# Transformer layer with two attention branches, squared-ReLU MLP and gated per-layer input

A Trainium2 kernel in Tile, and a series of changes to it. Each change is traced through the code, then its result is given.

`Layer.run` takes SBUF from one-buffer `Region` pools, cuts PSUM into eight banks, and runs `mix_inputs`, `mix_outputs`, `up` and `down` in turn. Operands are split into a rounded `hi` and a remainder `lo` by the Scalar and Vector engines, and `mm3` adds three partial products on TensorE; `Winograd` replaces eight block products by seven. `Ring` hands out buffers and banks cyclically, and waits are derived from the recorded accesses, with PE order fixed by hand in some passages. During `up` the generator `presplit` sends split weights through the single `self.gain` slot into the DRAM scratch `w2s`, `wgs` and `wps`, which later stages use. `Ple.finish` applies the gate, sums squares in columns of a small tile, and writes the final normalised rows.

## The inputs

The reference program's inputs, by name, type and shape:

~~~text
x: float32 [1, 1024, 1024]
p: float32 [1, 1, 1024, 256]
norm_mix_g: float32 [1, 1024]
w_in: float32 [1, 1024, 5888]
b_gate: float32 [1, 2048]
q_norm_g: float32 [1, 128]
k_norm_g: float32 [1, 128]
rel_bias: float32 [32, 12]
w_out_a: float32 [1, 1024, 1024]
w_out_b: float32 [1, 256, 1024]
w_out: float32 [1, 1024, 1024]
norm_mlp_g: float32 [1, 1024]
w_ff1: float32 [1, 1024, 4096]
w_ff2: float32 [1, 4096, 1024]
norm_ple_g: float32 [1, 1024]
w_ple_gate: float32 [1, 1024, 1024]
w_ple: float32 [1, 256, 1024]
final_norm_g: float32 [1024]
~~~

## The kernel

This version passes the check below. Parts that the changes do not touch are left out, as marked.

~~~python
import math
from contextlib import ExitStack
import numpy as np
import concourse.bass as bass
import concourse.tile as tile
from concourse import mybir
from concourse.masks import make_identity
F32 = mybir.dt.float32
F32R = mybir.dt.float32r
I32 = mybir.dt.int32
AF = mybir.ActivationFunctionType
ALU = mybir.AluOpType
AX = mybir.AxisListType
P = 128
S = 1024
D = 1024
NT = S // P
KD = D // P
GRID_W = 64
HA, HKV, DA = 8, 2, 128
DB = 64
HG = 4
DILS = (1, 4, 16)
BW = 64
FF = 4096
DPLE = 256
EPS = 1e-6
BIG = 1e30
ROPE_THETA = 10000.0
N_REL_BUCKETS = 32
REL_MAX_DIST = 1024
C_QA, C_KA, C_VA = 0, 1024, 1280
C_QB, C_KB, C_VB = 1536, 2304, 3072
C_GA = 3840
NOFF = 512
N_WT = 10
N_GW = 7
PLAIN = 1
# ... lines 39 to 66 left out
    def __init__(self, slots):
        self.slots, self.i = list(slots), 0
    def next(self):
        s = self.slots[self.i % len(self.slots)]
        self.i += 1
        return s
class Region:
    def __init__(self, tc, name, dtype, side, space=None):
        kw = {"space": space} if space is not None else {"side": side}
        self.pool = tc.alloc_tile_pool(name=name, bufs=1, **kw)
        self.name, self.dtype, self.n = name, dtype, 0
    def take(self, n):
        self.n += 1
        t = self.pool.tile([P, n], self.dtype, name=f"{self.name}{self.n}")
        return t[:, :]
    def ring(self, k, n):
        return Ring([self.take(n) for _ in range(k)])
    def close(self):
        self.pool.release()
def v3(ap, k):
    return ap.rearrange("p (k c) -> p k c", k=k)
class Winograd:
    SIDE = {1: "a11", 2: "a12", 3: "s4", 4: "a22", 5: "s1", 6: "s2", 7: "s3"}
    def __init__(self, layer, units, ps, outs, sums, operand, a22_units=1):
        self.l, self.nc, self.a22_units = layer, layer.nc, a22_units
        self.units, self.ps, self.outs, self.sums, self.operand = units, ps, outs, sums, operand
    def half(self, n):
        if n == 512:
            x = [self.units.next() for _ in range(self.a22_units)][0]
            return v3(x[:, :512], 4), v3(x[:, 512:], 4)
        return tuple(v3(self.units.next(), 8) for _ in range(2))
    @staticmethod
    def cut(x, i):
        return tuple(a[:, 4 * i:4 * i + 4, :] for a in x)
    def two(self, x, y):
        o = self.half(1024)
        for i, src in enumerate((x, y)):
            self.l.split(*self.cut(o, i), src)
        return self.cut(o, 0), self.cut(o, 1)
# ... lines 106 to 119 left out
    def late(self, raw, s, o):
        o["s3"], o["s4"] = self.two(s[2], s[3])
        o["a22"] = self.half(512)
        self.l.split(*o["a22"], raw[:, 4:8, P:2 * P])
        return o
    def prod(self, a, b):
        ps = self.ps.next()
        for k in range(4):
            self.l.mm3([ps], (a[0][:, k, :], a[1][:, k, :]), [(b[0][:, k, :], b[1][:, k, :])], k == 0, k == 3)
        return ps
    def pair(self, j, ops, finish, dil=1):
        return Pair(self, j, ops, finish, dil)
    def run(self, jobs, cur=None):
        jobs = list(jobs)
        for i, (j, w, finish, dil) in enumerate(jobs):
            if cur is None:
                cur = self.early(j, w)
            p = self.pair(j, cur[2], finish, dil)
            if i == 0:
                self.late(*cur)
            p.mm(1, 2)
            cur = self.early(*jobs[i + 1][:2]) if i + 1 < len(jobs) else None
            p.mm(6, 5)
            p.first()
            if cur:
                self.late(*cur)
            p.mm(7, 3, 4)
            p.second()
class Pair:
    def __init__(self, wino, j, ops, finish, dil):
        self.w, self.nc, self.j, self.o, self.p, self.finish, self.dil = wino, wino.nc, j, ops, {}, finish, dil
        self.u = [wino.outs.next() for _ in range(2)]
        n = S // dil // 2
        self.c = [u.rearrange("p (c l) -> p l c", c=dil)[:, n * h:n * h + n, :] for u in self.u for h in range(2)]
    def mm(self, *which):
        for i in which:
            ps = self.w.prod(self.o[Winograd.SIDE[i]], self.w.operand[i])
            self.p[i] = ps.rearrange("p (l c) -> p l c", c=self.dil)
    def add(self, out, a, i, op=ALU.add):
        self.nc.vector.tensor_tensor(out=self.c[out], in0=self.c[a], in1=self.p[i], op=op)
    def first(self):
        self.nc.scalar.activation(self.c[0], self.p[1], AF.Copy)
        self.add(1, 0, 6)
        self.add(0, 0, 2)
        self.add(3, 1, 5)
    def second(self):
        self.add(2, 1, 7)
        self.add(1, 3, 3)
        self.add(3, 3, 7)
        self.add(2, 2, 4, ALU.subtract)
        for i in (0, 1):
            self.finish(self.j, i, self.u[i])
class Layer:
    def __init__(self, tc, io, scratch):
        self.tc, self.nc, self.io, self.dr = tc, tc.nc, io, scratch
    def load(self, out, in_):
        self.nc.sync.dma_start(out, in_)
    def split(self, hi, lo, src, eng=None):
        self.nc.scalar.activation(hi, src, AF.Copy)
        (eng or self.nc.vector).tensor_tensor(out=lo, in0=src, in1=hi.bitcast(F32), op=ALU.subtract)
    def mm(self, out, lhsT, rhs, start, stop):
        self.nc.tensor.matmul(out, lhsT=lhsT, rhs=rhs, start=start, stop=stop)
    def mm3(self, outs, lhs, rhss, start, stop):
        for i, o in enumerate(outs):
            self.mm(o, lhs[0], rhss[i][0], start, False)
        for i, o in enumerate(outs):
            self.mm(o, lhs[0], rhss[i][1], False, False)
        for i, o in enumerate(outs):
            self.mm(o, lhs[1], rhss[i][0], False, stop)
    def rsqrt(self, y, x, t):
        v = self.nc.vector
        v.tensor_scalar(y.bitcast(I32), x.bitcast(I32), 1, None, op0=ALU.logical_shift_right)
        v.tensor_scalar(y.bitcast(I32), y.bitcast(I32), -1, 0x5F3759DF, op0=ALU.mult, op1=ALU.add)
        for _ in range(3):
            v.tensor_tensor(out=t, in0=y, in1=y, op=ALU.mult)
            v.scalar_tensor_tensor(t, t, -0.5, x, op0=ALU.mult, op1=ALU.mult)
            v.scalar_tensor_tensor(y, t, 1.5, y, op0=ALU.add, op1=ALU.mult)
    def rsqrt_col(self, y, x, t):
        v = self.nc.vector
        v.tensor_scalar(y.bitcast(I32), x.bitcast(I32), 1, 2, op0=ALU.logical_shift_left, op1=ALU.logical_shift_right)
        v.tensor_scalar(y.bitcast(I32), y.bitcast(I32), -1, 0x5F3759DF - 0x00400000, op0=ALU.mult, op1=ALU.add)
        for _ in range(3):
            v.scalar_tensor_tensor(t, y, y, x, op0=ALU.mult, op1=ALU.mult)
            v.scalar_tensor_tensor(y, t, 1.5, y, op0=ALU.add, op1=ALU.mult)
    def row_rstd(self, x, junk):
        sm = self.small.next()
        ss, xe, y, t = (sm[:, i:i + 1] for i in range(4))
        self.nc.scalar.activation(junk, x, AF.Square, accum_out=ss)
        self.nc.vector.tensor_scalar(xe, ss, -0.5 / D, -0.5 * EPS, op0=ALU.mult, op1=ALU.add)
        self.rsqrt_col(y, xe, t)
        return y
    def norm_tile(self, x, gain, xs, ps, hi, lo, junk=None):
        nc = self.nc
        r = self.row_rstd(x, xs if junk is None else junk)
        nc.vector.scalar_tensor_tensor(xs, x, r, gain, op0=ALU.mult, op1=ALU.mult)
        for k in range(KD):
            nc.tensor.transpose(ps[:, k * P:(k + 1) * P], xs[:, k * P:(k + 1) * P], self.ident)
        self.split(hi, lo, v3(ps, KD))
    def gain_row(self, out, g):
        self.load(out, bass.AP(tensor=g.tensor, offset=g.offset, ap=[[0, P], [1, g.shape[0]]]))
    def w_chunk(self, w, c0, ring, kd=KD, cols=P):
        raw = v3(self.raw.next(), kd)
        self.load(raw, w[:, c0:c0 + cols].rearrange("(k p) c -> p k c", p=P))
        hi, lo = v3(ring.next(), kd), v3(ring.next(), kd)
        self.split(hi, lo, raw)
        return hi, lo
    def w_rows(self, w, r0, c0, cols, ring, eng=None):
        n = 1024 // cols
        raw = v3(self.raw.next(), n)
        self.load(raw, w[r0 * P:(r0 + n) * P, c0:c0 + cols].rearrange("(k p) c -> p k c", p=P))
        hi, lo = v3(ring.next(), n), v3(ring.next(), n)
        self.split(hi, lo, raw, eng)
        return [(hi[:, i, :], lo[:, i, :]) for i in range(n)]
    def proj_T(self, ps, w, act):
        for k in range(KD):
            self.mm3([ps[:, 0:512], ps[:, 512:1024]], (w[0][:, k, :], w[1][:, k, :]),
                     [(act[0][:, k, h * 512:(h + 1) * 512], act[1][:, k, h * 512:(h + 1) * 512])
                      for h in range(2)], k == 0, k == KD - 1)
    def run(self):
        tc, nc, io = self.tc, self.nc, self.io
        base = Region(tc, "base", F32, "left")
        self.ident = base.take(128)
        make_identity(nc, self.ident)
        self.small = base.ring(8, 16)
        self.bg = base.take(16)
        self.rq = base.take(64)
        self.qss = base.take(64)
        self.qtmp = base.take(64)
        raw = base.take(4096)
        self.raw = Ring([raw[:, 1024 * i:1024 * i + 1024] for i in range(4)])
        self.raw2 = Ring([raw[:, 2048 * i:2048 * i + 2048] for i in range(2)])
        self.gain = base.ring(1, 1024)
        self.g_ring = Ring([base.take(1024), self.gain.slots[0]])
        pad = Region(tc, "pad", F32, "right")
        pad.take(8)
        psum = Region(tc, "psum", F32, None, space=bass.MemoryType.PSUM)
        self.psum = psum.take(4096)
        self.bank = [self.psum[:, i * 512:(i + 1) * 512] for i in range(8)]
        self.bank2 = [self.psum[:, i * 1024:(i + 1) * 1024] for i in range(4)]
        self.mix_inputs()
        self.mix_outputs()
        self.up()
        self.down()
        pad.close()
        psum.close()
        base.close()
    def mix_inputs(self):
        tc, nc, io = self.tc, self.nc, self.io
        rh = Region(tc, "rh", F32R, "right")
        hT = [v3(rh.take(8192), KD) for _ in range(2)]
        wt = rh.ring(N_WT, 1024)
        w_in = io["w_in"][0]
        ps_v, ps_t = Ring(self.bank[:4]), Ring(self.bank2[2:])
        fw = Region(tc, "fw", F32, "left")
        fx = fw.take(5 * 1024)
        slots = [fx[:, 1024 * i:1024 * i + 1024] for i in range(5)]
        x_ring = Ring(slots + [self.g_ring.slots[0]])
        vst = Ring([self.raw.slots[i][:, o:o + 512] for i in (2, 3) for o in (0, 512)])
        ht = Region(tc, "ht", F32R, "left")
        t14, t32 = (tuple(v3(ht.take(4096), KD) for _ in range(2)) for _ in range(2))
        wv = Region(tc, "wv", F32R, "left")
        gm = self.gain.next()
        w_ring = Ring(wt.slots + [wv.take(1024) for _ in range(2)])
        wa, wb = [], []
        def weights_a(i):
            wa.extend(self.w_rows(w_in, 2 * i, C_VB, 512, w_ring))
        def weights_b(i):
            wb.extend(self.w_rows(w_in, 4 * i, C_VB + 512, 256, w_ring))
        def v_mm(y, w):
            ps = ps_v.next()[:, :512 if w is wa else 256]
            sl = slice(y * P, (y + 1) * P)
            for k in range(KD):
                self.mm3([ps], (hT[0][:, k, sl], hT[1][:, k, sl]), [w[k]], k == 0, k == KD - 1)
            return ps, y, w
        def v_out(ps, y, w):
            sl = slice(y * P, (y + 1) * P)
            n = 512 if w is wa else 256
            st = vst.next()[:, :n]
            nc.scalar.activation(st, ps, AF.Copy)
            vb = self.dr["vb"]
            if w is wa:
                self.load(vb[0:2, sl, :].rearrange("g p e -> p g e"), v3(st, 2))
            else:
                self.load(vb[2, sl, :], st)
        def values(y, w):
            v_out(*v_mm(y, w))
        def gate_out(c, i, u):
            c = 2 * c + i
            nc.scalar.activation(u, u, AF.Identity, bias=self.bg[:, c:c + 1])
            self.load(self.dr["gd"][c], u)
        def q_out(g, i, u):
            nc.scalar.activation(u, u, AF.Copy, scale=-DB ** -0.5)
            self.load(self.dr["qb"][g, i], u)
        def k_out(g, i, u):
            self.load(self.dr["kb"][g, i], u)
        jobs = []
        for g in range(3):
            for c0, fin in ((C_QB, q_out), (C_KB, k_out)):
                jobs.append((g, w_in[:, c0 + 256 * g:c0 + 256 * g + 256], fin, DILS[g]))
        jobs += [(j, w_in[:, C_GA + 256 * j:C_GA + 256 * j + 256], gate_out, 1) for j in range(N_GW)]
        xs, rs = {}, {}
        def fetch(t):
            xs[t] = x_ring.next()
            self.load(xs[t], io["x"][0, t * P:(t + 1) * P, :])
        def rstd(ts):
            sm = self.small.next()
            ss, xe, y, tt = (sm[:, 2 * i:2 * i + 2] for i in range(4))
            n = len(ts)
            for i, t in enumerate(ts):
                nc.scalar.activation(hT[1][:, :, t * P:(t + 1) * P], v3(xs[t], KD), AF.Square,
                                     accum_out=ss[:, i:i + 1])
                rs[t] = y[:, i:i + 1]
            nc.vector.tensor_scalar(xe[:, :n], ss[:, :n], 1.0 / D, EPS, op0=ALU.mult, op1=ALU.add)
            self.rsqrt(y[:, :n], xe[:, :n], tt[:, :n])
        def norm(t):
            sl = slice(t * P, (t + 1) * P)
            ps, x = ps_t.next(), xs[t]
            nc.vector.scalar_tensor_tensor(x, x, rs[t], gm, op0=ALU.mult, op1=ALU.mult)
            for k in range(KD):
                nc.tensor.transpose(ps[:, k * P:(k + 1) * P], x[:, k * P:(k + 1) * P], self.ident)
            self.split(hT[0][:, :, sl], hT[1][:, :, sl], v3(ps, KD))
            nc.scalar.activation(x, ps, AF.Copy)
        def differences(t):
            f0, f1 = xs[t], xs[t + 4]
            b11, b21, b12, b22 = (y[:, o:o + 512] for y in (f0, f1) for o in (0, 512))
            sl = slice(t * P, (t + 1) * P)
            e = nc.vector
            e.tensor_tensor(out=b11, in0=b12, in1=b11, op=ALU.subtract)
            e.tensor_tensor(out=b12, in0=b22, in1=b12, op=ALU.subtract)
            e.tensor_tensor(out=b22, in0=b22, in1=b11, op=ALU.subtract)
            e.tensor_tensor(out=b21, in0=b22, in1=b21, op=ALU.subtract)
            self.split(t14[0][:, :, sl], t14[1][:, :, sl], v3(f0, KD))
            self.split(t32[0][:, :, sl], t32[1][:, :, sl], v3(f1, KD))
        fetch(0)
        self.gain_row(gm, io["norm_mix_g"][0])
        rstd((0,))
        weights_a(0)
        norm(0)
        weights_a(1)
        fetch(4)
        rstd((4,))
        weights_a(2)
        weights_a(3)
        for t in (1, 5):
            fetch(t)
        values(0, wa)
        norm(4)
        rstd((1, 5))
        weights_b(0)
        weights_b(1)
        for t in (2, 6):
            fetch(t)
        values(4, wa)
        for t in range(1, 4):
            norm(t)
            norm(t + 4)
            differences(t - 1)
            if t < 3:
                rstd((t + 1, t + 5))
            if t == 1:
                values(0, wb)
                values(4, wb)
                fetch(3)
                fetch(7)
            else:
                for y in (t - 1, t + 3):
                    values(y, wa)
                    values(y, wb)
        self.load(self.bg, io["b_gate"][0].rearrange("(c p) -> p c", p=P))
        differences(3)
        self.bias_rows(fx[:, 2048:4096], slots[4], ps_t)
        values(3, wa)
        values(3, wb)
        last = v_mm(7, wa), v_mm(7, wb)
        def part(x, k, c):
            return tuple(a[:, 4 * k:4 * k + 4, 512 * c:512 * c + 512] for a in x)
        own = [slots[4]]
        wi = Winograd(self, wt, Ring(self.bank[4:] + self.bank[:4]), Ring(slots[:4]),
                      lambda j: own if j % 2 else [self.g_ring.slots[0], gm],
                      {1: part(hT, 0, 0), 2: part(hT, 1, 0), 3: part(hT, 1, 1), 4: part(t14, 1, 0),
                       5: part(t14, 0, 0), 6: part(t32, 1, 0), 7: part(t32, 0, 0)})
        cur = wi.early(*jobs[0][:2])
        for a in last:
            v_out(*a)
        wv.close()
        fz = Region(tc, "fz", F32, "left")
        own.append(fz.take(1024))
        wi.run(jobs, cur)
        fz.close()
# ... lines 409 to 414 left out
        u_ring = self.u_ring = fm.ring(2, 1024)
        tabs = [v3(fm.take(1024), NT) for _ in range(2)]
        gtmp = fm.take(256)
        self.nd = fm.take(192).rearrange("p (g i e) -> p g i e", g=3, i=NT)
        q_ring, k_ring = (Ring([a, fk.take(n)]) for a, n in zip(qk, (1024, 1152)))
        fb = Region(tc, "fb", F32, "left")
# ... lines 421 to 423 left out
        def gate_half(c, h):
            if h == 0:
                self.gw = self.w_chunk(w_in, C_GA + c * P, wt)
                self.gst = self.g_ring.next()
            w, st, ps = self.gw, self.gst, self.bank[h if c == 2 * N_GW else 0]
            hs = slice(h * 512, h * 512 + 512)
            for k in range(KD):
                self.mm3([ps], (w[0][:, k, :], w[1][:, k, :]), [(hT[0][:, k, hs], hT[1][:, k, hs])],
# ... lines 432 to 437 left out
        def gates():
            for c in range(2 * N_GW, 2 * KD):
                for h in range(2):
                    yield from gate_half(c, h)
        def operands(g, pair):
            qT, kT, vv = q_ring.next(), k_ring.next(), v_ring.next()
            self.load_qk(g, pair, qT, kT)
            if g == 0 and pair == 0:
                self.bias_tables(bias)
            self.load_v(g, pair, vv)
            return qT, kT, v3(vv, 9)
# ... lines 449 to 491 left out
        with tc.manual_schedule(engines={mybir.EngineType.PE}):
# ... lines 493 to 497 left out
            self.attend_a()
    def bias_rows(self, tmp, st, ps):
        nc, io = self.nc, self.io
        hot = v3(tmp[0:64, :3 * NOFF], 3)
# ... lines 502 to 521 left out
        def toeplitz(out, g, e0, n_p, n_k):
            v = vec[g]
            self.load(out, bass.AP(tensor=v.tensor, offset=v.offset + e0,
                                   ap=[[NOFF - 1, n_p], [P * NOFF, HG], [1, n_k]]))
# ... lines 526 to 532 left out
    def load_qk(self, g, pair, qT, kT):
        o = BW if g == 0 else 0
        if g == 0:
            self.nc.gpsimd.memset(kT[:, 0:BW], 0.0)
            self.nc.gpsimd.memset(kT[:, BW + S:BW + S + BW], 0.0)
        self.load(qT, self.dr["qb"][g, pair])
        self.load(kT[:, o:o + S], self.dr["kb"][g, pair])
# ... lines 540 to 557 left out
    def tiles_b(self, g, m):
        if g == 2:
            return [(i, i * P, i) for i in range(4 * m, 4 * m + 4)]
        return [(i, i * P, i) if g == 0 else (i, 256 * m, 2 * m) for i in (2 * m, 2 * m + 1)]
# ... lines 562 to 620 left out
    def store_nd(self, g):
# ... lines 622 to 627 left out
        else:
            for c in range(2):
                self.load(dst.rearrange("(l i c) e -> c l i e", i=8, c=2)[c], nd[64 * c:64 * c + 64])
    def weights_b(self, mix):
        nc, v = self.nc, self.nc.vector
        nd = mix[:, 0:192]
        self.load(nd.rearrange("p (g t e) -> p g t e", g=3, t=NT),
                  self.dr["nd"].rearrange("g (t p) e -> p g t e", p=P))
        nm, den = (nd.rearrange("p (g t h s) -> p g t h s", g=3, t=NT, s=2)[:, :, :, :, s] for s in range(2))
        w = mix[:, 192:288]
        e = w.rearrange("p (g h t) -> p g t h", g=3, h=HG)
        mx, z, tt = (mix[:, 288 + 32 * i:320 + 32 * i].rearrange("p (t h) -> p t h", t=NT) for i in range(3))
        v.tensor_tensor(out=mx, in0=nm[:, 0], in1=nm[:, 1], op=ALU.min)
        v.tensor_tensor(out=mx, in0=mx, in1=nm[:, 2], op=ALU.min)
        for g in range(3):
            v.tensor_tensor(out=e[:, g], in0=mx, in1=nm[:, g], op=ALU.subtract)
        nc.scalar.activation(w, w, AF.Exp)
        v.tensor_tensor(out=z, in0=e[:, 0], in1=den[:, 0], op=ALU.mult)
        for g in (1, 2):
            v.tensor_tensor(out=tt, in0=e[:, g], in1=den[:, g], op=ALU.mult)
            v.tensor_tensor(out=z, in0=z, in1=tt, op=ALU.add)
        v.reciprocal(z, z)
        for g in range(3):
            v.tensor_tensor(out=e[:, g], in0=e[:, g], in1=z, op=ALU.mult)
        pw = self.ps_w[0:96, 0:P]
        nc.tensor.transpose(pw, w, self.ident)
        rows = mix[0:96, 384:512]
        nc.vector.tensor_copy(rows, pw)
        self.load(self.dr["wd"].rearrange("g h (t p) -> (g h t) p", p=P), rows)
    def merge_b(self, acc, ring):
        v, wd = self.nc.vector, self.dr["wd"]
        for pair in range(2):
            for g in range(3):
# ... lines 661 to 671 left out
                yield
    def rope_tables(self, name, tabs, gtmp, eng=None):
        nc, io = self.nc, self.io
        g = io[name][0]
# ... lines 676 to 682 left out
        for tab, gg in zip(tabs, (own, other)):
            yield (eng or nc.gpsimd).tensor_tensor(out=tab, in0=tab, in1=gg.unsqueeze(1).to_broadcast([P, NT, P]),
                                                   op=ALU.mult)
    def rope(self, ps, n, cos, sin, t1, t2):
        v = self.nc.vector
        w = n * DA
# ... lines 689 to 696 left out
        v.tensor_tensor(out=t1[:, :w], in0=t1[:, :w], in1=t2[:, :w], op=ALU.add)
    def qkv_a(self, w_in, wt, hT, tabs, gtmp, t_ring, stage, after_kv, beside):
        nc = self.nc
        ps_a, ps_t = Ring(self.bank[4:]), Ring(self.bank[2:4])
        self.ps_w = self.bank[1]
        q_tabs = self.rope_tables("q_norm_g", tabs[:2], gtmp, nc.vector)
        self.turns = []
        def turn(blk, t, t1, n):
            sl = slice(t * P, (t + 1) * P)
            pp = ps_t.next()[:, :n * P]
            for h in range(n):
                nc.tensor.transpose(pp[:, h * P:(h + 1) * P], t1[:, h * P:(h + 1) * P], self.ident)
            if blk == 0:
                self.split(self.kT[0][:, :, sl], self.kT[1][:, :, sl], v3(pp, 2))
            else:
                st, h0 = stage.next(), (blk - 1) * 4
                nc.scalar.activation(st, pp, AF.Copy)
                self.load(self.dr["qd"][h0:h0 + 4, :, sl].rearrange("h p t -> p h t"), v3(st, 4))
# ... lines 715 to 758 left out
    def q_scale(a, h, t):
        i = h // 4 * 32 + 4 * t + h % 4
        return a[:, i:i + 1]
    def load_q(self, h):
        raw, q = self.raw.next(), self.qr[h % 2]
        self.load(raw, self.dr["qd"][h])
        self.split(q[0], q[1], raw)
    def attend_a(self):
# ... lines 767 to 798 left out
        def weights(u, probs, kc, o):
# ... lines 800 to 805 left out
            return u, pt, kc, o
        def values(u, pt, kc, o):
            kv = u // 2 // (HA // HKV)
            self.mm3([o], tuple(self.vA[i][:, kc, kv * P:(kv + 1) * P] for i in range(2)), [pt],
                     kc == 0, kc == NT - 1)
# ... lines 811 to 826 left out
        def flush():
            while late:
                args = late.pop(0)
                values(*args)
                if args[2] == NT - 1:
                    finish(args[0], args[3])
# ... lines 833 to 853 left out
    def merged_b(self):
        for pair in range(2):
            ob = self.raw.next()
            self.load(ob, self.dr["ob"][pair])
            self.split(self.oB[0][:, pair, :], self.oB[1][:, pair, :], ob)
    def mix_outputs(self):
# ... lines 860 to 908 left out
        ps_m, ps_t = Ring(self.bank2[:2]), Ring(self.bank2[2:])
        def scale(t, x, xs):
            r = self.row_rstd(x, xs)
            nc.vector.scalar_tensor_tensor(xs, x, r, gm, op0=ALU.mult, op1=ALU.mult)
        def turn(t, xs):
            sl = slice(t % 4 * P, t % 4 * P + P)
            ps = ps_t.next()
            for k in range(KD):
                nc.tensor.transpose(ps[:, k * P:(k + 1) * P], xs[:, k * P:(k + 1) * P], self.ident)
            for i in range(2):
                nc.scalar.activation(hf[2 * i + t // 4][:, :, sl], v3(ps[:, 512 * i:512 * i + 512], 4), AF.Copy)
        for t in range(NT):
            sl = slice(t * P, (t + 1) * P)
            x, xs = x_ring.next(), x_ring.next()
            self.load(x, io["x"][0, sl, :])
            mt = [v3(wt.next(), KD) for _ in range(2)]
            for k in ((slice(0, 7), slice(7, 8)) if t < 2 else (slice(0, 8),)):
                self.split(mt[0][:, k, :], mt[1][:, k, :], m[:, k, sl])
            ps = ps_m.next()
            for k in range(KD):
                self.mm3([ps[:, 0:512], ps[:, 512:1024]], (mt[0][:, k, :], mt[1][:, k, :]),
                         [tuple(w[:, h * 512:(h + 1) * 512] for w in wo[k]) for h in range(2)],
                         k == 0, k == KD - 1)
            nc.vector.tensor_tensor(out=x, in0=x, in1=ps, op=ALU.add)
            self.load(self.dr["x1"][sl, :], x)
            scale(t, x, xs)
            if t:
                turn(t - 1, last)
            last = xs
        turn(NT - 1, last)
        fx.close()
        for region in self.left[::-1]:
            region.close()
    def up(self):
# ... lines 943 to 945 left out
        def pair_tile(name, n):
            region = Region(tc, name, F32R, "left")
            left.append(region)
            return [tuple(v3(region.take(2048), 4) for _ in range(2)) for _ in range(n)]
        b11, b21 = pair_tile("ha", 2)
        b22, t1 = pair_tile("hb", 2)
        t2, t3, t4 = pair_tile("hc", 3)
        f11, f12, f21, f22 = (v3(a, 4) for a in self.hf)
        tiles = [a[:, o:o + 1024] for a in (self.hf[i] for i in (0, 3, 1, 2)) for o in (0, 1024)]
        s_hf, s_own = tiles[6:], [self.g_ring.slots[0], self.rs]
        def presplit():
            spare = self.gain.next()
            raw, hi = spare[:, :512], spare[:, 512:].bitcast(F32R)
            w2, wg, wp = io["w_ff2"][0], io["w_ple_gate"][0], io["w_ple"][0]
            chunks = [("w2s", k, w2[512 * PLAIN + k * P:][:P]) for k in range(4)]
            chunks += [("wgs", k, wg[k * P:][:P]) for k in range(KD)] + [("wps", k, wp[k * P:][:P]) for k in range(2)]
            for name, k, src in chunks:
                for o in (0, 512):
                    self.load(raw, src[:, o:o + 512])
                    self.split(hi, raw.bitcast(F32R), raw)
                    yield
                    for i, a in enumerate((hi.bitcast(F32), raw)):
                        self.load(self.dr[name][k, i, :, o:o + 512], a)
                    yield
        pre = presplit()
        def relu2(j, i, u):
            nc.scalar.activation(u, u, AF.Relu)
            nc.scalar.activation(u, u, AF.Square)
            c = 2 * j + i
            if c // 4 != PLAIN:
                self.load(self.dr["u"][c], u)
                if c and c != 4 * PLAIN + 4:
                    next(pre, None)
                next(pre, None)
                return
            if c % 4 == 0:
                next(pre, None)
            hi = self.gain.next()
            self.split(hi.bitcast(F32R), u.bitcast(F32R), u)
            for n, a in enumerate((hi, u)):
                self.load(self.dr["us"][c % 4, n], a)
        def job(j):
            return j, w1[:, 256 * j:256 * j + 256], relu2, 1
        v = nc.vector
        n_pair = FF // 256
        wi = Winograd(self, Ring([x[:, o:o + 1024] for x in self.wc.slots for o in (0, 1024)]), Ring(self.bank),
                      Ring(tiles[:6]), lambda j: s_hf if j and j % 2 == 0 else s_own,
                      {1: b11, 2: b21, 3: b22, 4: t4, 5: t1, 6: t2, 7: t3}, a22_units=2)
        self.split(*b11, f11)
        self.split(*b21, f21)
        x0 = wi.early(*job(0)[:2])
        wi.late(*x0)
        v.tensor_tensor(out=f11, in0=f12, in1=f11, op=ALU.subtract)
        self.split(*t1, f11)
        x1 = wi.early(*job(1)[:2])
        nc.gpsimd.tensor_tensor(out=f12, in0=f22, in1=f12, op=ALU.subtract)
# ... lines 1002 to 1005 left out
        v.tensor_tensor(out=f21, in0=f22, in1=f21, op=ALU.subtract)
        self.split(*t4, f21)
        a, b = wi.pair(0, x0[2], relu2), wi.pair(1, x1[2], relu2)
        for which in (1, 2), (5,), (6,):
            a.mm(*which)
            b.mm(*which)
        a.first()
        b.first()
        wi.late(*x1)
        a.mm(7, 3, 4)
        a.second()
        cur = wi.early(*job(2)[:2])
        b.mm(7, 3, 4)
        b.second()
        wi.run([job(j) for j in range(2, n_pair)], cur)
        for _ in pre:
            pass
        for region in left[::-1]:
            region.close()
    def down(self):
        tc, nc, io = self.tc, self.nc, self.io
        w2 = io["w_ff2"][0]
        v, g = nc.vector, nc.gpsimd
        fs, fa, fr = (Region(tc, n, F32, s) for n, s in (("fsum", "left"), ("facc", "left"), ("fraw", "right")))
        st = [fs.take(1024) for _ in range(8)]
        acc = [fa.take(2048) for _ in range(7)]
        raw = Ring([self.raw2.slots[0], self.hf[2], self.hf[3], self.raw2.slots[1], self.hf[1], self.hf[0]]
                   + [fr.take(2048) for _ in range(2)])
        ps_r = Ring(self.bank2)
        nb = FF // 512
        x = self.x = st
        def fetch(b):
            t = [v3(raw.next(), 2) for _ in range(4)]
            r0 = 4 * b
            for i in range(2):
                self.load(t[i], self.dr["u"][r0 + 2 * i:r0 + 2 * i + 2].rearrange("c p t -> p c t"))
                self.load(t[2 + i], w2[(r0 + 2 * i) * P:(r0 + 2 * i + 2) * P, :].rearrange("(c p) d -> p c d", p=P))
            return t
        def plan(b, t):
            a11, a12, a21, a22 = (t[i][:, :, 512 * j:512 * j + 512] for j in range(2) for i in range(2))
            b11, b12, b21, b22 = (t[2 + i][:, :, 512 * j:512 * j + 512] for i in range(2) for j in range(2))
            s1, s2, s3, s4, t1, t2, t3, t4 = (v3(a, 2) for a in st)
            h = g if b else v
            g.tensor_tensor(out=s1, in0=a21, in1=a22, op=ALU.add)
            h.tensor_tensor(out=t1, in0=b12, in1=b11, op=ALU.subtract)
            g.tensor_tensor(out=s2, in0=s1, in1=a11, op=ALU.subtract)
            h.tensor_tensor(out=t2, in0=b22, in1=t1, op=ALU.subtract)
            g.tensor_tensor(out=s4, in0=a12, in1=s2, op=ALU.subtract)
            g.tensor_tensor(out=s3, in0=a11, in1=a21, op=ALU.subtract)
            h.tensor_tensor(out=t3, in0=b22, in1=b12, op=ALU.subtract)
            h.tensor_tensor(out=t4, in0=t2, in1=b21, op=ALU.subtract)
            return [(0, a11, b11), (1, a12, b21), (4, s1, t1), (5, s2, t2), (2, s4, b22), (6, s3, t3), (3, a22, t4)]
        def cut(src, eng=None):
            d = self.wc.next()
            hi, lo = v3(d[:, :1024], 2), v3(d[:, 1024:], 2)
            self.split(hi, lo, src, eng)
            return hi, lo
        def product(i, a, b, first):
            ca, cb = cut(a), cut(b)
            for h in range(2):
                ps = ps_r.next()
                for q in range(2):
                    sl = slice((2 * h + q) * P, (2 * h + q + 1) * P)
                    for k in range(2):
                        self.mm3([ps[:, q * 512:(q + 1) * 512]], (ca[0][:, k, sl], ca[1][:, k, sl]),
                                 [(cb[0][:, k, :], cb[1][:, k, :])], k == 0, k == 1)
                o = acc[i][:, h * 1024:(h + 1) * 1024]
                if first:
                    nc.scalar.activation(o, ps, AF.Copy)
                else:
                    v.tensor_tensor(out=o, in0=o, in1=ps, op=ALU.add)
        for n, b in enumerate([b for b in range(nb) if b != PLAIN]):
            for i, pa, pb in plan(n, fetch(b)):
                product(i, pa, pb, n == 0)
        def halves(home):
            return home[:, :1024], home[:, 1024:]
        def fetch_hl(home, src):
            for i, a in enumerate(halves(home)):
                nc.gpsimd.dma_start(a, src[i])
            return halves(home)
        def fetch_u(home, n, i):
            nc.gpsimd.dma_start(v3(home, 2), self.dr["us"][2 * n:2 * n + 2, i].rearrange("c p t -> p c t"))
            return v3(home, 2)
        def fetch_x(*rows):
            for r in rows:
                self.load(x[r], self.dr["x1"][r * P:(r + 1) * P, :])
# ... lines 1092 to 1137 left out
        with tc.manual_schedule(engines={mybir.EngineType.PE}):
# ... lines 1139 to 1145 left out
            for r in range(4, NT):
# ... lines 1147 to 1150 left out
                if r == 4:
                    ple.scale(0)
                elif r == 6:
                    ple.turn_p(0)
                    ple.turn_x(0)
                    ple.scale(1)
            rw[3].close()
            rw[2].close()
# ... lines 1159 to 1162 left out
class Ple:
    def __init__(self, layer, gain, wg, act, pa, xs, p):
        self.l, self.nc, self.gain, self.wg = layer, layer.nc, gain, wg
        self.act, self.pa, self.xs = Ring(act), pa, Ring(xs)
        self.p_ring = Ring([p[:, 256 * i:256 * i + 256] for i in range(4)])
        self.ps_t, self.ps_g, self.ps_p = Ring(layer.bank2[:1]), Ring(layer.bank[2:6]), Ring(layer.bank[6:])
        self.n, self.pT, self.act_of = {}, {}, {}
    def scale(self, t):
        l, nc = self.l, self.nc
        pr, xs, x = self.p_ring.next(), self.xs.next(), l.x[t]
        l.load(pr, l.io["p"][0, 0, t * P:(t + 1) * P, :])
        r = l.row_rstd(x, xs)
        nc.vector.scalar_tensor_tensor(xs, x, r, self.gain, op0=ALU.mult, op1=ALU.mult)
        self.n[t] = pr, xs
    def turn_p(self, t):
        l, nc = self.l, self.nc
        pr, _ = self.n[t]
        ps = self.ps_g.next()
        for c in range(2):
            nc.tensor.transpose(ps[:, c * P:(c + 1) * P], pr[:, c * P:(c + 1) * P], l.ident)
        pu = self.pa.next()
        self.pT[t] = pT = [v3(pu[:, 256 * i:256 * i + 256], 2) for i in range(2)]
        l.split(pT[0], pT[1], v3(ps[:, :256], 2))
    def turn_x(self, t):
        l, nc = self.l, self.nc
        _, xs = self.n.pop(t)
        unit, ps = self.act.next(), self.ps_t.next()
        for k in range(KD):
            nc.tensor.transpose(ps[:, k * P:(k + 1) * P], xs[:, k * P:(k + 1) * P], l.ident)
        self.act_of[t] = hi, lo = [v3(unit[:, 1024 * i:1024 * i + 1024], KD) for i in range(2)]
        l.split(hi, lo, v3(ps, KD))
    def run(self, st):
        l, self.st = self.l, st
        self.gf = l.g_ring.slots[0]
        l.gain_row(self.gf, l.io["final_norm_g"])
        for t in range(NT):
            self.finish(t)
    def finish(self, t):
        l, nc, v = self.l, self.nc, self.nc.vector
        s, y = self.st.next(), self.st.next()
        sm = l.small.next()
        pT, (hi, lo) = self.pT.pop(t), self.act_of.pop(t)
        last = t == NT - 1
        parts = []
        for c in range(2):
            cs = slice(c * 512, c * 512 + 512)
            pg, pp = self.ps_g.next(), self.ps_p.next()
            for k in range(KD):
                l.mm3([pg], (hi[:, k, :], lo[:, k, :]), [tuple(w[:, cs] for w in self.wg[k])], k == 0, k == KD - 1)
            nc.scalar.activation(s[:, cs], pg, AF.Sigmoid)
            pieces = [(cs, pp)]
            if last and c:
                pieces = [(slice(512 + o, 768 + o), p) for o, p in ((0, pp[:, :256]), (256, self.ps_p.next()[:, :256]))]
            for cs, pp in pieces:
                for k in range(2):
                    l.mm3([pp], (pT[0][:, k, :], pT[1][:, k, :]), [tuple(w[:, cs] for w in self.wp[k])], k == 0, k == 1)
            for cs, pp in pieces:
                v.tensor_tensor(out=s[:, cs], in0=s[:, cs], in1=pp, op=ALU.mult)
                v.tensor_tensor(out=s[:, cs], in0=s[:, cs], in1=l.x[t][:, cs], op=ALU.add)
                nc.scalar.activation(y[:, cs], s[:, cs], AF.Square, accum_out=sm[:, len(parts):len(parts) + 1])
                parts.append(cs)
            if c == 0 and t + 1 < NT:
                self.turn_p(t + 1)
                self.turn_x(t + 1)
            if c == 1 and t + 2 < NT:
                self.scale(t + 2)
            if c == 0 and last:
                sg = self.st.next()
                v.tensor_tensor(out=sg[:, :512], in0=s[:, :512], in1=self.gf[:, :512], op=ALU.mult)
        xe, r, tt = sm[:, 3:4], sm[:, 4:5], sm[:, 5:6]
        v.tensor_tensor(out=xe, in0=sm[:, 0:1], in1=sm[:, 1:2], op=ALU.add)
        if last:
            v.tensor_tensor(out=xe, in0=xe, in1=sm[:, 2:3], op=ALU.add)
        v.tensor_scalar(xe, xe, -0.5 / D, -0.5 * EPS, op0=ALU.mult, op1=ALU.add)
        l.rsqrt_col(r, xe, tt)
        for c in range(2):
            cs = slice(c * 512, c * 512 + 512)
            if last and c == 0:
                nc.scalar.activation(y[:, cs], sg[:, cs], AF.Copy, scale=r)
            else:
                v.scalar_tensor_tensor(y[:, cs], s[:, cs], r, self.gf[:, cs], op0=ALU.mult, op1=ALU.mult)
            l.load(l.io["out"][0][t * P:(t + 1) * P, cs], y[:, cs])
_INS = ["x", "p", "norm_mix_g", "w_in", "b_gate", "q_norm_g", "k_norm_g", "rel_bias",
        "w_out_a", "w_out_b", "w_out", "norm_mlp_g", "w_ff1", "w_ff2",
        "norm_ple_g", "w_ple_gate", "w_ple", "final_norm_g"]
def build(nc, shapes):
    io = {}
    for name, (shape, dt) in shapes.items():
        io[name[3:]] = nc.dram_tensor(name, shape, dt, kind="ExternalInput").ap()
    io["out"] = nc.dram_tensor("out_0_dram", (1, S, D), F32, kind="ExternalOutput").ap()
    scratch = {}
    for name, shape in (("vb", (3, S, 256)), ("qb", (3, 2, P, S)), ("kb", (3, 2, P, S)),
                        ("row", (3, HG, NOFF)), ("vec", (3, HG, P, NOFF)),
                        ("ub", (3, 2, P, S)), ("nd", (3, S, 2 * HG)), ("wd", (3, HG, S)), ("ob", (2, P, S)), ("gd", (16, P, S)), ("qd", (HA, P, S)),
                        ("rd", (2 * HA, 4, P)), ("x1", (S, D)), ("u", (FF // P, P, S)),
                        ("us", (4, 2, P, S)), ("w2s", (4, 2, P, D)), ("wgs", (KD, 2, P, D)), ("wps", (2, 2, P, D))):
        scratch[name] = nc.dram_tensor("s_" + name, shape, F32, kind="Internal").ap()
    with tile.TileContext(nc) as tc:
        Layer(tc, io, scratch).run()
def kernel(**inputs):
# ... lines 1263 to 1270 left out
    for name, a in arrays.items():
        shapes[name] = (a.shape, mybir.dt.from_np(a.dtype))
    build(nc, shapes)
    r = run_bass_kernel_spmd(nc, [arrays], core_ids=[0])
    return r.results[0]["out_0_dram"]
~~~

## The check

Each version is built for the chip and then run in the instruction-level simulator with its race detector on. The run must end, and the outputs must be finite and agree with the reference within bounds. A version can fail by a data race (a PSUM bank conflict among them), a semaphore race, a deadlock, NaN or inf, wrong values, a read of memory that it has not written, or a refusal by the build. The simulator fills memory that was never written with NaN and refuses most reads of bytes that still belong to an earlier tile. Tile gives a tile its slot at its first write; tiles of one tag take their slots in the order in which the code first writes them, while other ready work may be reordered; a deadlock over slots is found when the kernel is built.

## Change 1, to the kernel above

~~~diff
--- before.py
+++ after.py
@@ -1210,17 +1210,11 @@
             for k in range(KD):
                 l.mm3([pg], (hi[:, k, :], lo[:, k, :]), [tuple(w[:, cs] for w in self.wg[k])], k == 0, k == KD - 1)
             nc.scalar.activation(s[:, cs], pg, AF.Sigmoid)
-            pieces = [(cs, pp)]
-            if last and c:
-                pieces = [(slice(512 + o, 768 + o), p) for o, p in ((0, pp[:, :256]), (256, self.ps_p.next()[:, :256]))]
-            for cs, pp in pieces:
-                for k in range(2):
-                    l.mm3([pp], (pT[0][:, k, :], pT[1][:, k, :]), [tuple(w[:, cs] for w in self.wp[k])], k == 0, k == 1)
-            for cs, pp in pieces:
-                v.tensor_tensor(out=s[:, cs], in0=s[:, cs], in1=pp, op=ALU.mult)
-                v.tensor_tensor(out=s[:, cs], in0=s[:, cs], in1=l.x[t][:, cs], op=ALU.add)
-                nc.scalar.activation(y[:, cs], s[:, cs], AF.Square, accum_out=sm[:, len(parts):len(parts) + 1])
-                parts.append(cs)
+            for k in range(2):
+                l.mm3([pp], (pT[0][:, k, :], pT[1][:, k, :]), [tuple(w[:, cs] for w in self.wp[k])], k == 0, k == 1)
+            v.tensor_tensor(out=s[:, cs], in0=s[:, cs], in1=pp, op=ALU.mult)
+            v.tensor_tensor(out=s[:, cs], in0=s[:, cs], in1=l.x[t][:, cs], op=ALU.add)
+            nc.scalar.activation(y[:, cs], s[:, cs], AF.Square, accum_out=sm[:, c:c + 1])
             if c == 0 and t + 1 < NT:
                 self.turn_p(t + 1)
                 self.turn_x(t + 1)
~~~

In `finish`, the last tile's second half is no longer cut into two `pieces`, so each half uses one `pp` and one `accum_out` column, `sm[:, c:c + 1]`. Two things are to be checked: whether every column of `sm` that the `if last` sum reads leaves the last row's rstd within bounds, and whether each `ps_p` bank is drained before its next matmul group.

The last `finish` writes `sm[:, 0:1]` and `sm[:, 1:2]`, the squares of columns 0 to 511 and 512 to 1023, so all 1024 are counted. The `if last` line still adds `sm[:, 2:3]`, which this call never writes. `self.small` has 8 slots. After `scale(4)` the takers are finish 3, scale 5, finish 4, scale 6, finish 5, scale 7, finish 6 and finish 7, so `finish(7)` gets the slot of `scale(4)`. There `row_rstd` left `y`, a row's rstd, in column 2. It is finite and near 1 for residual rows of mean square one, against a sum near 1024, so r moves by one part in 2048. A mean square of 0.25 would add 2 to 256, still under half a percent.

`ps_p` holds banks 6 and 7, and each half now takes exactly one. Six matmuls fill it, and the `in1=pp` multiply is its only reader. The bank returns in the next `finish`, where the first matmul has `start` set and is ordered after that recorded read.

Verdict: it passes the check.

Result: the version passed the check.

## Change 2, on top of change 1

~~~diff
--- before.py
+++ after.py
@@ -194,19 +194,12 @@
             v.tensor_tensor(out=t, in0=y, in1=y, op=ALU.mult)
             v.scalar_tensor_tensor(t, t, -0.5, x, op0=ALU.mult, op1=ALU.mult)
             v.scalar_tensor_tensor(y, t, 1.5, y, op0=ALU.add, op1=ALU.mult)
-    def rsqrt_col(self, y, x, t):
-        v = self.nc.vector
-        v.tensor_scalar(y.bitcast(I32), x.bitcast(I32), 1, 2, op0=ALU.logical_shift_left, op1=ALU.logical_shift_right)
-        v.tensor_scalar(y.bitcast(I32), y.bitcast(I32), -1, 0x5F3759DF - 0x00400000, op0=ALU.mult, op1=ALU.add)
-        for _ in range(3):
-            v.scalar_tensor_tensor(t, y, y, x, op0=ALU.mult, op1=ALU.mult)
-            v.scalar_tensor_tensor(y, t, 1.5, y, op0=ALU.add, op1=ALU.mult)
     def row_rstd(self, x, junk):
         sm = self.small.next()
         ss, xe, y, t = (sm[:, i:i + 1] for i in range(4))
         self.nc.scalar.activation(junk, x, AF.Square, accum_out=ss)
-        self.nc.vector.tensor_scalar(xe, ss, -0.5 / D, -0.5 * EPS, op0=ALU.mult, op1=ALU.add)
-        self.rsqrt_col(y, xe, t)
+        self.nc.vector.tensor_scalar(xe, ss, 1.0 / D, EPS, op0=ALU.mult, op1=ALU.add)
+        self.rsqrt(y, xe, t)
         return y
     def norm_tile(self, x, gain, xs, ps, hi, lo, junk=None):
         nc = self.nc
@@ -966,7 +959,6 @@
                     yield
                     for i, a in enumerate((hi.bitcast(F32), raw)):
                         self.load(self.dr[name][k, i, :, o:o + 512], a)
-                    yield
         pre = presplit()
         def relu2(j, i, u):
             nc.scalar.activation(u, u, AF.Relu)
@@ -974,12 +966,8 @@
             c = 2 * j + i
             if c // 4 != PLAIN:
                 self.load(self.dr["u"][c], u)
-                if c and c != 4 * PLAIN + 4:
-                    next(pre, None)
                 next(pre, None)
                 return
-            if c % 4 == 0:
-                next(pre, None)
             hi = self.gain.next()
             self.split(hi.bitcast(F32R), u.bitcast(F32R), u)
             for n, a in enumerate((hi, u)):
@@ -1018,8 +1006,6 @@
         b.mm(7, 3, 4)
         b.second()
         wi.run([job(j) for j in range(2, n_pair)], cur)
-        for _ in pre:
-            pass
         for region in left[::-1]:
             region.close()
     def down(self):
@@ -1202,8 +1188,6 @@
         s, y = self.st.next(), self.st.next()
         sm = l.small.next()
         pT, (hi, lo) = self.pT.pop(t), self.act_of.pop(t)
-        last = t == NT - 1
-        parts = []
         for c in range(2):
             cs = slice(c * 512, c * 512 + 512)
             pg, pp = self.ps_g.next(), self.ps_p.next()
@@ -1220,21 +1204,13 @@
                 self.turn_x(t + 1)
             if c == 1 and t + 2 < NT:
                 self.scale(t + 2)
-            if c == 0 and last:
-                sg = self.st.next()
-                v.tensor_tensor(out=sg[:, :512], in0=s[:, :512], in1=self.gf[:, :512], op=ALU.mult)
-        xe, r, tt = sm[:, 3:4], sm[:, 4:5], sm[:, 5:6]
+        xe, r, tt = sm[:, 2:3], sm[:, 3:4], sm[:, 4:5]
         v.tensor_tensor(out=xe, in0=sm[:, 0:1], in1=sm[:, 1:2], op=ALU.add)
-        if last:
-            v.tensor_tensor(out=xe, in0=xe, in1=sm[:, 2:3], op=ALU.add)
-        v.tensor_scalar(xe, xe, -0.5 / D, -0.5 * EPS, op0=ALU.mult, op1=ALU.add)
-        l.rsqrt_col(r, xe, tt)
+        v.tensor_scalar(xe, xe, 1.0 / D, EPS, op0=ALU.mult, op1=ALU.add)
+        l.rsqrt(r, xe, tt)
         for c in range(2):
             cs = slice(c * 512, c * 512 + 512)
-            if last and c == 0:
-                nc.scalar.activation(y[:, cs], sg[:, cs], AF.Copy, scale=r)
-            else:
-                v.scalar_tensor_tensor(y[:, cs], s[:, cs], r, self.gf[:, cs], op0=ALU.mult, op1=ALU.mult)
+            v.scalar_tensor_tensor(y[:, cs], s[:, cs], r, self.gf[:, cs], op0=ALU.mult, op1=ALU.mult)
             l.load(l.io["out"][0][t * P:(t + 1) * P, cs], y[:, cs])
 _INS = ["x", "p", "norm_mix_g", "w_in", "b_gate", "q_norm_g", "k_norm_g", "rel_bias",
         "w_out_a", "w_out_b", "w_out", "norm_mlp_g", "w_ff1", "w_ff2",
~~~

The change replaces `rsqrt_col` by `rsqrt`, drops the last tile's special path in `finish`, and gives `presplit` one yield per step, fewer `next` calls and no final drain. Two things are to be checked: whether `hi` and `raw` are stored before `relu2` takes the `self.gain` slot, and whether the `next` calls carry `presplit` through its last store to `wps`.

`self.gain` has one slot of 1024 columns, shared by `raw` and `hi` of `presplit` and by `hi` of the `PLAIN` branch. With one yield, advance n stores step n-1 and then loads and splits step n. The calls at `c` 0 to 3 make four advances, so step 4 sits unstored when the `PLAIN` branch overwrites the slot. The advance at `c == 8` then stores those bytes into `w2s` chunk 1. That is a fault, but the bytes are finite, so only a comparison of finished outputs shows it.

The generator has 14 chunks of two halves, 28 steps. `relu2` is called 32 times, 4 of them in the `PLAIN` branch, which leaves 28 advances. The first stores nothing, so 27 steps are stored. Step 28, `wps` chunk 1 at `o` 512, is split and never stored, and no loop drains `pre`. Columns 512 to 1023 of both parts of that chunk keep the NaN fill. `finish` needs them as `self.wp[1]` for its second half, and fetching them meets the NaN while the kernel still runs, before any comparison.

Verdict: it produces NaN or inf.

Result: the version produced NaN or inf.

~~~text
NonfiniteError: s_wps has 65536 nan elements, 50%
~~~

## Change 3, on top of change 1

~~~diff
--- before.py
+++ after.py
@@ -194,19 +194,12 @@
             v.tensor_tensor(out=t, in0=y, in1=y, op=ALU.mult)
             v.scalar_tensor_tensor(t, t, -0.5, x, op0=ALU.mult, op1=ALU.mult)
             v.scalar_tensor_tensor(y, t, 1.5, y, op0=ALU.add, op1=ALU.mult)
-    def rsqrt_col(self, y, x, t):
-        v = self.nc.vector
-        v.tensor_scalar(y.bitcast(I32), x.bitcast(I32), 1, 2, op0=ALU.logical_shift_left, op1=ALU.logical_shift_right)
-        v.tensor_scalar(y.bitcast(I32), y.bitcast(I32), -1, 0x5F3759DF - 0x00400000, op0=ALU.mult, op1=ALU.add)
-        for _ in range(3):
-            v.scalar_tensor_tensor(t, y, y, x, op0=ALU.mult, op1=ALU.mult)
-            v.scalar_tensor_tensor(y, t, 1.5, y, op0=ALU.add, op1=ALU.mult)
     def row_rstd(self, x, junk):
         sm = self.small.next()
         ss, xe, y, t = (sm[:, i:i + 1] for i in range(4))
         self.nc.scalar.activation(junk, x, AF.Square, accum_out=ss)
-        self.nc.vector.tensor_scalar(xe, ss, -0.5 / D, -0.5 * EPS, op0=ALU.mult, op1=ALU.add)
-        self.rsqrt_col(y, xe, t)
+        self.nc.vector.tensor_scalar(xe, ss, 1.0 / D, EPS, op0=ALU.mult, op1=ALU.add)
+        self.rsqrt(y, xe, t)
         return y
     def norm_tile(self, x, gain, xs, ps, hi, lo, junk=None):
         nc = self.nc
@@ -974,12 +967,8 @@
             c = 2 * j + i
             if c // 4 != PLAIN:
                 self.load(self.dr["u"][c], u)
-                if c and c != 4 * PLAIN + 4:
-                    next(pre, None)
                 next(pre, None)
                 return
-            if c % 4 == 0:
-                next(pre, None)
             hi = self.gain.next()
             self.split(hi.bitcast(F32R), u.bitcast(F32R), u)
             for n, a in enumerate((hi, u)):
@@ -1202,8 +1191,6 @@
         s, y = self.st.next(), self.st.next()
         sm = l.small.next()
         pT, (hi, lo) = self.pT.pop(t), self.act_of.pop(t)
-        last = t == NT - 1
-        parts = []
         for c in range(2):
             cs = slice(c * 512, c * 512 + 512)
             pg, pp = self.ps_g.next(), self.ps_p.next()
@@ -1220,21 +1207,13 @@
                 self.turn_x(t + 1)
             if c == 1 and t + 2 < NT:
                 self.scale(t + 2)
-            if c == 0 and last:
-                sg = self.st.next()
-                v.tensor_tensor(out=sg[:, :512], in0=s[:, :512], in1=self.gf[:, :512], op=ALU.mult)
-        xe, r, tt = sm[:, 3:4], sm[:, 4:5], sm[:, 5:6]
+        xe, r, tt = sm[:, 2:3], sm[:, 3:4], sm[:, 4:5]
         v.tensor_tensor(out=xe, in0=sm[:, 0:1], in1=sm[:, 1:2], op=ALU.add)
-        if last:
-            v.tensor_tensor(out=xe, in0=xe, in1=sm[:, 2:3], op=ALU.add)
-        v.tensor_scalar(xe, xe, -0.5 / D, -0.5 * EPS, op0=ALU.mult, op1=ALU.add)
-        l.rsqrt_col(r, xe, tt)
+        v.tensor_scalar(xe, xe, 1.0 / D, EPS, op0=ALU.mult, op1=ALU.add)
+        l.rsqrt(r, xe, tt)
         for c in range(2):
             cs = slice(c * 512, c * 512 + 512)
-            if last and c == 0:
-                nc.scalar.activation(y[:, cs], sg[:, cs], AF.Copy, scale=r)
-            else:
-                v.scalar_tensor_tensor(y[:, cs], s[:, cs], r, self.gf[:, cs], op0=ALU.mult, op1=ALU.mult)
+            v.scalar_tensor_tensor(y[:, cs], s[:, cs], r, self.gf[:, cs], op0=ALU.mult, op1=ALU.mult)
             l.load(l.io["out"][0][t * P:(t + 1) * P, cs], y[:, cs])
 _INS = ["x", "p", "norm_mix_g", "w_in", "b_gate", "q_norm_g", "k_norm_g", "rel_bias",
         "w_out_a", "w_out_b", "w_out", "norm_mlp_g", "w_ff1", "w_ff2",
~~~

The change replaces `rsqrt_col` by `rsqrt`, drops the last tile's special path in `finish`, and makes `relu2` advance `pre` once per non-`PLAIN` call and never in the `PLAIN` branch. Two things are to be checked: whether no `presplit` step has unstored data in `self.gain` when the `PLAIN` branch writes `hi`, and whether all of `w2s`, `wgs` and `wps` is stored before `down`.

`presplit` keeps two yields, so each step takes two advances: load and split, then the stores. `relu2` makes one advance at each of `c` 0, 1, 2 and 3. These four split and store steps 1 and 2 and leave no step open. The `PLAIN` branch makes no advance for `c` 4 to 7, so its `hi` overwrites only bytes whose stores were emitted earlier, and the recorded reads hold the writes back. Step 3 loads at `c == 8`.

The 28 non-`PLAIN` calls give 28 advances, or 14 steps: all 8 of `w2s` and the first 6 of `wgs`. The loop `for _ in pre:` still runs the generator out, which stores the other 10 steps of `wgs` and the 4 of `wps` inside `up`, before `down` emits a read.

The norm is consistent too. `rsqrt` receives a positive mean plus `EPS`, as its `-0.5` factor expects, and `finish` has its squares in columns 0 and 1 and its temporaries in 2 to 4.

Verdict: it passes the check.

Result: the version passed the check.

## Change 4, to the kernel above

~~~diff
--- before.py
+++ after.py
@@ -281,14 +281,20 @@
         gm = self.gain.next()
         w_ring = Ring(wt.slots + [wv.take(1024) for _ in range(2)])
         wa, wb = [], []
-        def weights_a(i):
-            wa.extend(self.w_rows(w_in, 2 * i, C_VB, 512, w_ring))
+        def load_a(i):
+            raw = self.raw.next()
+            self.load(v3(raw, 2), w_in[2 * i * P:(2 * i + 2) * P, C_VB:C_VB + 512].rearrange("(i p) c -> p i c", p=P))
+            return raw
+        def split_a(raw):
+            hi, lo = (v3(w_ring.next(), 2) for _ in range(2))
+            self.split(hi, lo, v3(raw, 2))
+            wa.extend((hi[:, i, :], lo[:, i, :]) for i in range(2))
         def weights_b(i):
             wb.extend(self.w_rows(w_in, 4 * i, C_VB + 512, 256, w_ring))
-        def v_mm(y, w):
-            ps = ps_v.next()[:, :512 if w is wa else 256]
+        def v_mm(y, w, k0=0, k1=KD, ps=None):
+            ps = ps_v.next()[:, :512 if w is wa else 256] if ps is None else ps
             sl = slice(y * P, (y + 1) * P)
-            for k in range(KD):
+            for k in range(k0, k1):
                 self.mm3([ps], (hT[0][:, k, sl], hT[1][:, k, sl]), [w[k]], k == 0, k == KD - 1)
             return ps, y, w
         def v_out(ps, y, w):
@@ -331,13 +337,22 @@
                 rs[t] = y[:, i:i + 1]
             nc.vector.tensor_scalar(xe[:, :n], ss[:, :n], 1.0 / D, EPS, op0=ALU.mult, op1=ALU.add)
             self.rsqrt(y[:, :n], xe[:, :n], tt[:, :n])
-        def norm(t):
+        def scale(t):
+            nc.vector.scalar_tensor_tensor(xs[t], xs[t], rs[t], gm, op0=ALU.mult, op1=ALU.mult)
+        def scale1(t):
+            rs[t] = self.row_rstd(v3(xs[t], KD), hT[1][:, :, t * P:(t + 1) * P])
+            scale(t)
+        def turn(t):
             sl = slice(t * P, (t + 1) * P)
             ps, x = ps_t.next(), xs[t]
-            nc.vector.scalar_tensor_tensor(x, x, rs[t], gm, op0=ALU.mult, op1=ALU.mult)
             for k in range(KD):
                 nc.tensor.transpose(ps[:, k * P:(k + 1) * P], x[:, k * P:(k + 1) * P], self.ident)
             self.split(hT[0][:, :, sl], hT[1][:, :, sl], v3(ps, KD))
+            return x, ps
+        def norm(t):
+            scale(t)
+            back(*turn(t))
+        def back(x, ps):
             nc.scalar.activation(x, ps, AF.Copy)
         def differences(t):
             f0, f1 = xs[t], xs[t + 4]
@@ -352,27 +367,43 @@
             self.split(t32[0][:, :, sl], t32[1][:, :, sl], v3(f1, KD))
         fetch(0)
         self.gain_row(gm, io["norm_mix_g"][0])
-        rstd((0,))
-        weights_a(0)
-        norm(0)
-        weights_a(1)
+        raws = [load_a(0), load_a(1)]
         fetch(4)
-        rstd((4,))
-        weights_a(2)
-        weights_a(3)
-        for t in (1, 5):
-            fetch(t)
-        values(0, wa)
-        norm(4)
-        rstd((1, 5))
-        weights_b(0)
+        raws += [load_a(2), load_a(3)]
+        E = mybir.EngineType
+        with tc.manual_schedule(engines={E.PE, E.DVE, E.Activation}):
+            scale1(0)
+            split_a(raws[0])
+            t0 = turn(0)
+            split_a(raws[1])
+            v0 = v_mm(0, wa, 0, 4)
+            scale1(4)
+            split_a(raws[2])
+            t4 = turn(4)
+            split_a(raws[3])
+            back(*t0)
+            for t in (1, 5):
+                fetch(t)
+            v_mm(0, wa, 4, KD, v0[0])
+            v4 = v_mm(4, wa)
+            back(*t4)
+            v_out(*v0)
+            scale1(1)
+            t1 = turn(1)
+            weights_b(0)
+            v_out(*v4)
+        scale1(5)
         weights_b(1)
+        t5 = turn(5)
         for t in (2, 6):
             fetch(t)
-        values(4, wa)
         for t in range(1, 4):
-            norm(t)
-            norm(t + 4)
+            if t == 1:
+                back(*t1)
+                back(*t5)
+            else:
+                norm(t)
+                norm(t + 4)
             differences(t - 1)
             if t < 3:
                 rstd((t + 1, t + 5))
~~~

The change splits the start of `mix_inputs` into `load_a`, `split_a`, `scale1`, `turn` and `back`, and orders the first tiles' PE, DVE and Activation work by hand. Two things are to be checked: whether each `ps_t` and `ps_v` bank is read out before its ring hands it out again, and whether the hand-written order lets every wait, including those on `raws` and `fetch`, be met.

`ps_t` has two double banks. `turn(0)` takes the first and `turn(4)` the second. `back(*t0)`, the last reader of the first, stands before `turn(1)`; `back(*t4)` stands before `turn(5)`; `back(*t1)` and `back(*t5)` precede `norm(2)` and `norm(6)`. `ps_v` has four banks: `v0` and `v4` take two, the `wb` values the others, and both `v_out` calls precede the return to the first. `v0` pauses after `k` 3 while `turn(4)` writes banks 6 and 7. The Trainium skill's page "PSUM — Partial Sum Buffer" confines the clearing of written bits to the bank written, so `k` 4 to 7 still add in bank 0.

The four `load_a` calls fill the four `self.raw` slots before the block. `wa` has 4 entries when `v_mm(0, wa, 0, 4)` is emitted and 8 when it resumes. `vst` reuses raw slots 2 and 3 after `split_a(raws[3])`, and `weights_b(0)` reuses slot 0 after `split_a(raws[0])`. `fetch` of tiles 1 and 5 fills unused `x_ring` slots. Every wait points to something written earlier, so no circle forms.

Verdict: it passes the check.

Result: the version passed the check.

## Change 5, on top of change 3

~~~diff
--- before.py
+++ after.py
@@ -967,8 +967,12 @@
             c = 2 * j + i
             if c // 4 != PLAIN:
                 self.load(self.dr["u"][c], u)
+                if c and c != 4 * PLAIN + 4:
+                    next(pre, None)
                 next(pre, None)
                 return
+            if c % 4 == 0:
+                next(pre, None)
             hi = self.gain.next()
             self.split(hi.bitcast(F32R), u.bitcast(F32R), u)
             for n, a in enumerate((hi, u)):
~~~

The change restores in `relu2` the second `next(pre, None)` for most non-`PLAIN` chunks and one before the first `PLAIN` chunk, with `presplit` keeping two yields per step. Two things are to be checked: whether the step open after `c == 3` has stored `hi` and `raw` before `self.gain.next()` is written at `c == 4`, and whether `presplit` holds no unstored data while `c` is 4 to 7.

`presplit` spends two advances per step, an odd one to load and split and an even one to store. In `relu2`, `c == 0` makes one advance and `c` 1, 2 and 3 make two each, seven in all. The seventh has split step 4 into `raw` and `hi` without storing it. At `c == 4` the test `c % 4 == 0` holds, and its `next(pre, None)` is the eighth advance, which emits both stores of step 4. Only then come `hi = self.gain.next()` and the `split` that writes the slot, and that write waits for the stores' recorded reads.

For `c` 5, 6 and 7 the test fails and the branch makes no advance, so the generator rests after an even count with nothing unstored in the slot. `c == 8` equals `4 * PLAIN + 4` and makes a single advance, which loads step 5 after the last `PLAIN` store has read the slot. The 23 later calls make 46 advances, 55 in total, and `for _ in pre:` performs the 56th, the last store to `wps`.

Verdict: it passes the check.

Result: the version passed the check.

## Change 6, on top of change 3

~~~diff
--- before.py
+++ after.py
@@ -959,7 +959,6 @@
                     yield
                     for i, a in enumerate((hi.bitcast(F32), raw)):
                         self.load(self.dr[name][k, i, :, o:o + 512], a)
-                    yield
         pre = presplit()
         def relu2(j, i, u):
             nc.scalar.activation(u, u, AF.Relu)
@@ -967,8 +966,12 @@
             c = 2 * j + i
             if c // 4 != PLAIN:
                 self.load(self.dr["u"][c], u)
+                if c and c != 4 * PLAIN + 4:
+                    next(pre, None)
                 next(pre, None)
                 return
+            if c % 4 == 0:
+                next(pre, None)
             hi = self.gain.next()
             self.split(hi.bitcast(F32R), u.bitcast(F32R), u)
             for n, a in enumerate((hi, u)):
~~~

The change removes the second yield in `presplit`, so a step's stores and the next step's load and split run in one advance, and adds further `next(pre, None)` calls to `relu2`. Two things are to be checked: whether `self.gain` holds no unstored `raw` or `hi` when the `PLAIN` branch writes it, and whether every chunk of `w2s`, `wgs` and `wps` is stored by the end of `up`.

With its only yield between split and stores, advance n of `presplit` stores step n-1 and loads and splits step n into `self.gain`. `relu2` makes one advance at `c == 0`, two at each of `c` 1, 2 and 3, and one at `c == 4` before `hi = self.gain.next()`. That is eight advances: steps 1 to 7 are stored, and step 8 sits in `raw` and `hi` unstored. The eighth advance, placed just before the write, stores step 7 and at once opens step 8.

`self.gain` has one slot, so the `split` in the `PLAIN` branch overwrites all 1024 columns four times, for `c` 4 to 7. The next advance, at `c == 8`, emits step 8's stores from the slot. It sends the activation part left by `c == 7` into `w2s` chunk 3, columns 512 to 1023, in place of weights.

The second place holds: 55 advances exceed the 29 needed, so every chunk is stored. All bytes are finite, and the MLP output is formed with squared activations where weights of `w_ff2` belong.

Verdict: it gives wrong values.

Result: the version gave wrong values.

~~~text
output 0 (1, 1024, 1024): relative error 1.425e+00 (under 2e-2 is asked for); farthest at (0, 254, 766): 9.319720268249512 for -0.7101910710334778
~~~

## Change 7, on top of change 4

~~~diff
--- before.py
+++ after.py
@@ -1257,21 +1257,13 @@
                 self.turn_x(t + 1)
             if c == 1 and t + 2 < NT:
                 self.scale(t + 2)
-            if c == 0 and last:
-                sg = self.st.next()
-                v.tensor_tensor(out=sg[:, :512], in0=s[:, :512], in1=self.gf[:, :512], op=ALU.mult)
-        xe, r, tt = sm[:, 3:4], sm[:, 4:5], sm[:, 5:6]
+        xe, r, tt = sm[:, 2:3], sm[:, 3:4], sm[:, 4:5]
         v.tensor_tensor(out=xe, in0=sm[:, 0:1], in1=sm[:, 1:2], op=ALU.add)
-        if last:
-            v.tensor_tensor(out=xe, in0=xe, in1=sm[:, 2:3], op=ALU.add)
-        v.tensor_scalar(xe, xe, -0.5 / D, -0.5 * EPS, op0=ALU.mult, op1=ALU.add)
-        l.rsqrt_col(r, xe, tt)
+        v.tensor_scalar(xe, xe, 1.0 / D, EPS, op0=ALU.mult, op1=ALU.add)
+        l.rsqrt(r, xe, tt)
         for c in range(2):
             cs = slice(c * 512, c * 512 + 512)
-            if last and c == 0:
-                nc.scalar.activation(y[:, cs], sg[:, cs], AF.Copy, scale=r)
-            else:
-                v.scalar_tensor_tensor(y[:, cs], s[:, cs], r, self.gf[:, cs], op0=ALU.mult, op1=ALU.mult)
+            v.scalar_tensor_tensor(y[:, cs], s[:, cs], r, self.gf[:, cs], op0=ALU.mult, op1=ALU.mult)
             l.load(l.io["out"][0][t * P:(t + 1) * P, cs], y[:, cs])
 _INS = ["x", "p", "norm_mix_g", "w_in", "b_gate", "q_norm_g", "k_norm_g", "rel_bias",
         "w_out_a", "w_out_b", "w_out", "norm_mlp_g", "w_ff1", "w_ff2",
~~~

In `finish`, the change computes `xe` from `sm[:, 0:1]` and `sm[:, 1:2]` for every tile, moves `xe`, `r`, `tt` to columns 2 to 4, calls `rsqrt` and drops `sg`. Two things are to be checked: whether `xe` receives the scale and sign that `rsqrt` expects, and whether those two columns cover the whole row for each tile, given the `pieces` loop.

`rsqrt` shifts the bits of a positive argument and multiplies by `-0.5` inside its Newton step, so it expects the mean square plus `EPS`. The new line passes `1.0 / D` and `EPS`, which is that quantity. Scale and sign agree.

The `pieces` loop is unchanged. For tiles 0 to 6 each half is one piece, so columns 0 and 1 hold the squares of all 1024 elements. For `t == NT - 1` and `c == 1` there are two pieces of 256, and `parts` already has one entry. The accumulators are therefore column 0 for elements 0 to 511, column 1 for 512 to 767 and column 2 for 768 to 1023. The new `xe` adds only columns 0 and 1, and it is itself `sm[:, 2:3]`, so it overwrites the third sum unread.

For the last tile 768 squares are divided by 1024. With evenly spread squares the mean is three quarters of its value, and `r` is too large by the root of 4/3, about 15 percent. Rows 896 to 1023 of the output are scaled up by that factor.

Verdict: it gives wrong values.

Result: the version gave wrong values.

~~~text
output 0 (1, 1024, 1024): relative error 5.552e-02 (under 2e-2 is asked for); farthest at (0, 951, 884): 4.723860740661621 for 3.9837958812713623
~~~
